# A change to a kernel

A Trainium2 kernel in Tile. Each change is traced through the code before it is run; then its result is given, and at the end why.

## The inputs

From the reference program:

~~~python
D_MODEL = 1024
BATCH = 1
SEQ = 256
DEPTH = 2
GRID_W = 64
CTX_LEN = 256
N_MIXERS = 4
Q_BLOCK = 128
ROPE_BASE = 10000.0
EPS = 1e-6
ADA_CHUNKS = 6
RET_HEADS = 4
RET_DK = D_MODEL // RET_HEADS
RET_DV = 2 * RET_DK
RET_CHUNK = 128
DIFF_HEADS = 8
DIFF_DH = D_MODEL // (2 * DIFF_HEADS)
DIFF_DV = 2 * DIFF_DH
NA_HEADS = 16
NA_DH = D_MODEL // NA_HEADS
NA_WIN_H = 8
NA_WIN_W = 16
MLA_HEADS = 16
MLA_Q_RANK = 256
MLA_KV_RANK = 128
MLA_NOPE = 64
MLA_ROPE = 32
MLA_V = 64
MLA_QK = MLA_NOPE + MLA_ROPE
FFN_HIDDEN = -(-8 * D_MODEL // (3 * 256)) * 256
HEAD_DIM = 64
ROT_DIM = HEAD_DIM // 4
ROPE_THETA = 500000.0
A_Q_HEADS = 8
A_KV_HEADS = 2
A_WINDOW = 128
B_GROUPS = ((128, 1), (512, 4), (2048, 16))
N_B_GROUPS = 3
B_HEADS_PER_GROUP = 4
D_FF = 4 * D_MODEL
PLE_DIM = 256
N_BRANCHES = 2
LN_EPS = 1e-5
DEEPNORM_ALPHA = (2 * DEPTH) ** 0.25
DEEPNORM_BETA = (8 * DEPTH) ** -0.25
A_Q_W = A_Q_HEADS * HEAD_DIM
A_KV_W = A_KV_HEADS * HEAD_DIM
B_W = B_HEADS * HEAD_DIM
def setup_inputs(seed=0):
    out = dict(first_inputs(seed))
    for name, value in second_inputs(seed + 1).items():
        if name != "x":
            out[name + "_2"] = value
    return out
def setup_inputs(seed=0):
    import zlib
    import numpy as np
    out = dict(_drawn_inputs(seed))
    spreads = {}
    factors = {'ret_norm_g': 8.0,
     'diff_q_norm_g': 8.0,
     'diff_k_norm_g': 8.0,
     'diff_lambda': 8.0,
     'diff_subln_g': 28.014,
     'b_gate_2': 8.0,
     'a_sink_2': 59.026,
     'w_branch_a_2': 3.319,
     'w_branch_b_2': 4.367,
     'b_ple_gate_2': 5.841}
    for name, (base, spread) in spreads.items():
        noise = np.random.default_rng([zlib.crc32(name.encode()), seed]).standard_normal(out[name].shape)
        drawn = base * np.exp(spread * noise) if base else spread * noise
        out[name] = __import__('jax').numpy.asarray(drawn.astype(out[name].dtype))
    for name, factor in factors.items():
        out[name] = (out[name] * factor).astype(out[name].dtype)
    return out
~~~

## The kernel

This version passes the check below. Parts that the changes do not touch are left out, as marked.

~~~python
import math
from contextlib import ExitStack
import concourse.bass as bass
import concourse.tile as tile
from concourse import bass_isa, mybir
from concourse._compat import with_exitstack
F32 = mybir.dt.float32
F32R = mybir.dt.float32r
BF16 = mybir.dt.bfloat16
AF = mybir.ActivationFunctionType
OP = mybir.AluOpType
AX = mybir.AxisListType
PSUM = bass.MemoryType.PSUM
D = 1024
RMS_EPS = 1e-6
LN_EPS = 1e-5
ALPHA = 4.0 ** 0.25
FFN = 2816
DFF = 4096
LAMBDA_INIT = 0.8 - 0.6 * math.exp(-0.3)
class Act:
    def __init__(self, hi, lo):
        self.hi, self.lo = hi, lo
@with_exitstack
def tile_blocks(ctx: ExitStack, tc: tile.TileContext, a, out, stop=None):
    nc = tc.nc
    pe, act, dve, pool = nc.tensor, nc.scalar, nc.vector, nc.gpsimd
    wp = ctx.enter_context(tc.tile_pool(name="weights", bufs=1))
    st = ctx.enter_context(tc.tile_pool(name="state", bufs=1))
    tp = ctx.enter_context(tc.tile_pool(name="temps", bufs=1))
    dr = ctx.enter_context(tc.tile_pool(name="dram", bufs=1, space=bass.MemoryType.DRAM))
    pp = ctx.enter_context(tc.tile_pool(name="psum", bufs=4, space=PSUM))
    SIZES = {"C0": 1024, "C1": 512, "P8": 2048, "P4": 1024, "D4": 1024, "G0": 1024, "G1": 1024}
# ... lines 34 to 37 left out
    def slot(tag, dt=F32R):
        return st.tile([128, SIZES[tag]], dt, tag=tag, name=tag)
    def t2(dt=F32):
        return tp.tile([128, 512], dt, tag="t2", name="t2", bufs=4)
    def tiny(n):
        if n > 8:
            return tp.tile([128, 16], F32, tag="tw", name="tw", bufs=2)[:, 0:n]
        return tp.tile([128, 8], F32, tag="ti", name="ti", bufs=20)[:, 0:n]
    def acc(rows=128, cols=512):
        return pp.tile([128, 512], F32, tag="acc", name="acc")[:rows, :cols]
    def sc(rows=128, cols=512):
        return pp.tile([128, 512], F32, tag="sc", name="sc", bufs=2)[:rows, :cols]
    def tr(cols=512):
        return pp.tile([128, 512], F32, tag="tr", name="tr", bufs=2)[:, :cols]
    def ta():
        return tp.tile([128, 512], F32, tag="ta", name="ta", bufs=4)
    def f(ap):
        return ap.bitcast(F32)
    def mm3(ps, lh, ll, rh, rl, start, stop):
        pe.matmul(ps, lh, rl, start=start, stop=False)
        pe.matmul(ps, lh, rh, start=False, stop=False)
        pe.matmul(ps, ll, rh, start=False, stop=stop)
    mhalf = st.tile([128, 8], F32, name="mhalf")
    pool.memset(mhalf, -0.5)
    act.activation(tiny(8), mhalf, AF.Tanh)
    cst = st.tile([128, 192], F32, name="cst")
    act.dma_start(cst, a["cst"])
    vec = st.tile([128, 224], F32, name="vec")
    nc.sync.dma_start(vec, a["vec"])
    row = st.tile([128, 280], F32, name="row")
    ident = cst[:, 0:128]
# ... lines 69 to 71 left out
    adab = vec[:, 16:112].rearrange("p (l c k) -> p l c k", l=2, c=6)
# ... lines 73 to 75 left out
    decay, qg, kg = row[:, 0:8], row[:, 8:72], row[:, 72:136]
    subg, sink = row[:, 136:264], row[:, 264:280]
# ... lines 78 to 85 left out
    def warm(n):
        z = slot("P4", F32)
        dve.memset(z[:, 0:512], 0.0)
        p = pp.tile([128, 512], F32, tag="acc", name="acc")
        for i in range(n):
            pe.matmul(p, z[:, 0:128], z[:, 0:512], start=True, stop=True)
    warm(5)
    def rsqrt(src, n, scale, eps):
        v = tiny(8)[:, :n]
        dve.tensor_scalar(v, src, scale, eps, op0=OP.mult, op1=OP.add)
        r = tiny(8)[:, :n]
        pool.tensor_tensor(r, v, mhalf[:, :n], op=OP.pow)
        return r
    def split(src, hi, lo):
        act.activation(hi, src, AF.Copy)
        dve.tensor_sub(lo, src, f(hi))
    def raw_units(src, kc, n):
        step = 1024 // n
        for k0 in range(0, kc, step):
            kk = min(step, kc - k0)
            r = wp.tile([128, 1024], F32, tag="raw", name="raw", bufs=3)[:, :kk * n]
            piece = src[:, k0:k0 + kk]
            if len(piece.shape) == 4:
                rv = r.rearrange("p (k s n) -> p k s n", k=kk, s=piece.shape[2])
                for i in range(piece.shape[2]):
                    nc.sync.dma_start(rv[:, :, i], piece[:, :, i])
            else:
                nc.sync.dma_start(r.rearrange("p (k n) -> p k n", n=n), piece)
            yield k0, kk, r
    bg, pace = [], [0.0, 120]
    def background(name, rate, jobs):
        bg.extend((name, rate, j) for j in jobs)
    def step():
        while bg:
            try:
                with tc.high_priority(offset=-pace[1]):
                    next(bg[0][2])
                return
            except StopIteration:
                bg.pop(0)
    def require(name):
        while any(b[0] == name for b in bg):
            step()
    def split_unit(r, n):
        h = wp.tile([128, 1024], F32R, tag="wh", name="wh", bufs=4)[:, :n]
        l = wp.tile([128, 1024], F32R, tag="wl", name="wl", bufs=4)[:, :n]
        split(r, h, l)
        return h, l
    def units(src, kc, n):
        for k0, kk, r in raw_units(src, kc, n):
            pace[0] = pace[0] + bg[0][1] if bg else 0.0
            while pace[0] >= 1:
                pace[0] -= 1
                step()
            h, l = split_unit(r, kk * n)
            hv, lv = h.rearrange("p (k n) -> p k n", n=n), l.rearrange("p (k n) -> p k n", n=n)
            yield k0, kk, hv, lv
    def rows_view(w):
        return w.rearrange("(k p) n -> p k n", p=128)
    def proj_tok(src, kc, tiles, n=512, t_outer=0):
        ps = [acc(cols=n) for _ in tiles]
        held = []
        for k0, kk, h, l in units(src, kc, n):
# ... lines 149 to 160 left out
    def run(g):
        r = None
        for r in g:
            pass
        return r
    def proj_feat(src, kc, n, x, t0, t1):
        ps = [acc(cols=t1 - t0) for _ in range(n // 128)]
        for k0, kk, h, l in units(src, kc, n):
            for i, p in enumerate(ps):
                for k in range(kk):
                    kg_ = k0 + k
                    w = slice(i * 128, (i + 1) * 128)
                    xh, xl = x.hi(kg_, t0, t1), x.lo(kg_, t0, t1)
                    mm3(p, h[:, k, w], l[:, k, w], xh, xl, kg_ == 0, kg_ == kc - 1)
        return ps
# ... lines 176 to 189 left out
    def ln_stats(xt):
        bs = tiny(12).rearrange("p (a b) -> p a b", a=2)
        for hf in range(2):
            dve.bn_stats(bs[:, hf], xt[:, hf * 512:(hf + 1) * 512])
        mv = tiny(2)
        dve.bn_aggr(mv, bs)
        return mv[:, 0:1], rsqrt(mv[:, 1:2], 1, 1.0, LN_EPS)
    def ln_rows(xt):
        mean, r = ln_stats(xt)
        nb = tiny(1)
        dve.scalar_tensor_tensor(nb, mean, -1.0, r, op0=OP.mult, op1=OP.mult)
        x0, x1 = xt[:, 0:512], xt[:, 512:1024]
        act.activation(x1, x1, AF.Identity, scale=r, bias=nb)
        dve.tensor_scalar(x0, x0, mean, r, op0=OP.subtract, op1=OP.mult)
        return [x0, x1]
    def turn(xn, c):
        ps = tr()
        for i in range(2):
            for t in range(2):
                o = ((c + i) % 4) * 128
                pe.transpose(ps[:, i * 256 + t * 128:i * 256 + t * 128 + 128], xn[t][(c + i) // 4][:, o:o + 128], ident)
        return ps.rearrange("p (c t) -> p c t", c=2)
    def affine(src, c, hi, lo, sc, sh):
        v = t2().rearrange("p (c t) -> p c t", c=2)
        act.activation(v[:, 0], src[:, 0], AF.Identity, scale=sc(c), bias=sh(c))
        dve.tensor_scalar(v[:, 1], src[:, 1], sc(c + 1), sh(c + 1), op0=OP.mult, op1=OP.add)
        split(v, hi, lo)
# ... lines 217 to 230 left out
    def proj_last(src, kc, tiles, epi, feat):
        ps = [[acc(), acc()] for _ in tiles] if len(tiles) == 2 else None
        assert ps or kc == 4
        def cols(k0, k1, n):
            return units(src[:, k0:k1, n * 512:(n + 1) * 512], k1 - k0, 512)
# ... lines 236 to 241 left out
        held = [list(cols(kc - 4, kc, n)) for n in range(2)]
        for t, (x, t0) in enumerate(tiles):
# ... lines 244 to 251 left out
            epi(t, p)
    def act256(hi, lo):
        hv, lv = hi.rearrange("p (c t) -> p c t", t=256), lo.rearrange("p (c t) -> p c t", t=256)
        x = Act(lambda k, a_, b_: hv[:, k, a_:b_], lambda k, a_, b_: lv[:, k, a_:b_])
        x.hv, x.lv = hv, lv
        x.quad = lambda k, col, hi: (hv if hi else lv)[:, k:k + 4, col:col + 128]
        return x
    def to_feat(s, hi, lo):
        pt = tr()
        for i in range(4):
            pe.transpose(pt[:, i * 128:(i + 1) * 128], s[:, i * 128:(i + 1) * 128], ident)
        split(pt.rearrange("p (c t) -> p c t", c=4), hi, lo)
    mods = [st.tile([128, 6, 8, 2], F32, name=f"mods{l}") for l in range(2)]
    tc_ = tiny(16)
    act.activation(tc_, cT, AF.Tanh, scale=0.5)
    sT = st.tile([128, 16], F32, name="sT")
    dve.scalar_tensor_tensor(sT, tc_, 1.0, cT, op0=OP.add, op1=OP.mult)
    dve.tensor_scalar(sT, sT, 0.5, None, op0=OP.mult)
    sTv = sT.rearrange("p (k s) -> p k s", s=2)
    sTh, sTl = [st.tile([128, 16], F32R, name=n_) for n_ in ("sTh", "sTl")]
    split(sT, sTh, sTl)
    sThv, sTlv = [t.rearrange("p (k s) -> p k s", s=2) for t in (sTh, sTl)]
    def ada_load(q):
        w = []
        for c in range(2):
            t = slot((("A2", "A3"), ("A4", "A5"), ("A6", "P8"), ("A2", "A3"))[q][c], F32).rearrange("p (k n) -> p k n", k=8)
            for k in (0, 4):
                nc.sync.dma_start(t[:, k:k + 4], rows_view(a["ada_w"][0])[:, k:k + 4, c * D + q * 256:c * D + q * 256 + 256])
            w.append(t)
        return w
    def ada_first(q, w):
        for c in range(2):
            ps = sc(rows=2, cols=256)
            for k0 in (0, 4):
                h, l = split_unit(w[c][:, k0:k0 + 4].rearrange("p k n -> p (k n)"), 1024)
                hv, lv = [t.rearrange("p (k n) -> p k n", n=256) for t in (h, l)]
                for k in range(4):
                    mm3(ps, sThv[:, k0 + k], sTlv[:, k0 + k], hv[:, k], lv[:, k], k0 + k == 0, k0 + k == 7)
            s = t2()[0:2, 0:256]
            act.activation(s, ps, AF.Copy)
            pt = tr(cols=4).rearrange("p (k s) -> p k s", s=2)
            for k in range(2):
                pe.transpose(pt[:, k], s[:, k * 128:(k + 1) * 128], ident[0:2, 0:2])
            dve.scalar_tensor_tensor(mods[0][:, c, q * 2:q * 2 + 2], pt, float(c),
                                     adab[:, 0, c, q * 2:q * 2 + 2].unsqueeze(2).to_broadcast([128, 2, 2]),
                                     op0=OP.add, op1=OP.add)
    def ada_cols(l, c, n, streams, gates=None, scratch=None):
        ac = [tp.tile([128, 256], F32, tag="ad", name="ad", bufs=2) for _ in streams]
        lo = c * D + n * 256
        if gates:
            for s in streams:
                nc.sync.dma_start(gates[s][:, n * 256:(n + 1) * 256], a["ada_b"][l, lo:lo + 256].partition_broadcast(128))
        for k0 in range(0, 8, 2):
            r = wp.tile([128, 512], F32, tag="rb", name="rb", bufs=2)
            rv = r.rearrange("p (k n) -> p k n", n=256)
            nc.sync.dma_start(rv, rows_view(a["ada_w"][l])[:, k0:k0 + 2, lo:lo + 256])
            for k in range(2):
                for s in streams:
                    w = sTv[:, k0 + k, s:s + 1]
                    if k0 + k == 0:
                        dve.tensor_scalar(ac[s], rv[:, k], w, None, op0=OP.mult)
                    else:
                        dve.scalar_tensor_tensor(ac[s], rv[:, k], w, ac[s], op0=OP.mult, op1=OP.add)
            yield
        for s in streams:
            rt = tp.tile([128, 256], F32, tag="ar", name="ar", bufs=1)
            pool.partition_all_reduce(rt, ac[s], 128, bass_isa.ReduceOp.add)
            if scratch is not None:
                nc.sync.dma_start(scratch[:, n * 256:(n + 1) * 256], rt[0:1])
                continue
            if gates:
                g = gates[s][:, n * 256:(n + 1) * 256]
                dve.tensor_add(g, g, rt)
                continue
            rv = rt.rearrange("p (k n) -> p k n", n=128)
            dve.tensor_tensor(rv, rv, ident.unsqueeze(1).to_broadcast([128, 2, 128]), op=OP.mult)
            m = tp.tile([128, 2], F32, tag="tb", name="tb", bufs=2)
            dve.tensor_reduce(m, rv, AX.X, OP.add)
            dve.scalar_tensor_tensor(mods[l][:, c, n * 2:n * 2 + 2, s], m, 1.0 if c in (1, 4) else 0.0,
                                     adab[:, l, c, n * 2:n * 2 + 2], op0=OP.add, op1=OP.add)
    def mod_fns(l, c, s):
        return (lambda k: mods[l][:, c + 1, k, s:s + 1]), (lambda k: mods[l][:, c, k, s:s + 1])
    def modulator(l, c, xs, acts):
        norm = {}
        def epi(t):
            norm[t] = rms_rows(xs[t])
        def feat(t):
            x, col, s = acts(t)
            feat_tile(norm[t], col, x, *mod_fns(l, c, s))
        return epi, feat
    def gated(xt, ps, gate, n):
        cs = slice(n * 512, (n + 1) * 512)
        t = t2()
        dve.tensor_tensor(t, ps, gate[:, cs], op=OP.mult)
        dve.tensor_add(xt[:, cs], xt[:, cs], t)
    ropeR_c = cb0[:, 0:512].rearrange("p (t d) -> p t d", t=2)
    ropeR_s = cb0[:, 512:1024].rearrange("p (t d) -> p t d", t=2)
    def act512(hh, hl):
        hv, lv = [[t.rearrange("p (c t) -> p c t", t=512) for t in ts] for ts in (hh, hl)]
        x = Act(lambda k, p, q: hv[k // 4][:, k % 4, p:q], lambda k, p, q: lv[k // 4][:, k % 4, p:q])
        x.pair = lambda k, col, hi: (hv if hi else lv)[k // 4][:, k % 4:k % 4 + 2, col:col + 256]
        x.quad = lambda k, col, hi: (hv if hi else lv)[k // 4][:, 0:4, col:col + 128]
        return x
# ... lines 355 to 384 left out
    log_gamma = st.tile([128, 8], F32, name="log_gamma")
    dve.tensor_scalar(log_gamma, decay, 0.0, None, op0=OP.min)
    dve.scalar_tensor_tensor(log_gamma, lg_p, -2.0, log_gamma, op0=OP.mult, op1=OP.add)
    ret_gh = st.tile([128, 16], F32, name="ret_gh")
    dve.tensor_scalar(ret_gh, ret_g, 0.5, None, op0=OP.mult)
    lg256, lg_neg = [st.tile([128, 8], F32, name=n_) for n_ in ("lg256", "lg_neg")]
    dve.tensor_scalar(lg256, log_gamma, 256.0, None, op0=OP.mult)
    dve.tensor_scalar(lg_neg, log_gamma, -1.0, None, op0=OP.mult)
    def mod_first(q):
        for s in range(2):
            sc, sh = mod_fns(0, 0, s)
            for k in (2 * q,):
                affine(xT[s][:, k:k + 2], k, h0.pair(k, s * 256, True), h0.pair(k, s * 256, False), sc, sh)
# ... lines 398 to 401 left out
    def ret_qk_src(h):
        return wqk[:, :, :, h * 256:(h + 1) * 256]
    def ret_decay(h):
        dt = slot("D4", F32).rearrange("p (j i) -> p j i", j=2)
        lf, lb = log_gamma[:, h:h + 1], log_gamma[:, 4 + h:5 + h]
        v2 = lambda t: t.rearrange("p (j i) -> p j i", j=2)
        u, v = t2(), t2()
        act.activation(u, cb1, AF.Exp, scale=lf, bias=lg256[:, h:h + 1])
        act.activation(v, cb1, AF.Exp, scale=lg_neg[:, 4 + h:5 + h], bias=lg256[:, 4 + h:5 + h])
        dve.tensor_tensor(dt[:, :, 0:256], v2(u), v2(v), op=OP.add)
        u, v = t2(), t2()
        dve.tensor_scalar(u, cb1, 0.0, lf, op0=OP.max, op1=OP.mult)
        dve.tensor_scalar(v, cb1, 0.0, lg_neg[:, 4 + h:5 + h], op0=OP.min, op1=OP.mult)
        dve.tensor_add(u, u, v)
        act.activation(dt[:, :, 256:512], v2(u), AF.Exp)
        for j in range(2):
            dg = dt[:, j, 256 + j * 128:384 + j * 128]
            dve.tensor_add(dg, dg, ident)
        return dt
# ... lines 421 to 439 left out
    def ret_in(h, g=None):
        qk, qkl = slot("A0"), slot("A1")
        qkv, qklv = [t.rearrange("p (c t) -> p c t", t=512) for t in (qk, qkl)]
        ret_qk(g or proj_tok(ret_qk_src(h), 8, tok4), qkv, qklv)
        vh, vl = [slot(t).rearrange("p (t d) -> p t d", t=4) for t in ("A2", "A3")]
        ps = run(proj_tok(wr[:, :, 2048 + h * 512:2560 + h * 512], 8, tok4))
        for t in range(4):
            split(ps[t], vh[:, t], vl[:, t])
        return qkv, qklv, vh, vl
# ... lines 449 to 463 left out
    def ret_gate(h):
        sg = slot("A6", F32).rearrange("p (c t) -> p c t", c=4)
        ps = proj_feat(wr[:, :, 4096 + h * 512:4608 + h * 512], 8, 512, h0, 0, 512)
        for c in range(4):
            th = t2()
            act.activation(th, ps[c], AF.Tanh, scale=0.5)
            dve.scalar_tensor_tensor(th, th, 1.0, ps[c], op0=OP.add, op1=OP.mult)
            act.activation(sg[:, c], th, AF.Copy, scale=ret_gh[:, h * 4 + c:h * 4 + c + 1])
        return sg
    def ret_av(loc, cro, vh, vl, sg, place):
# ... lines 474 to 505 left out
        return Act(lambda k, p, q: zv[:, k, p:q], lambda k, p, q: zlv[:, k, p:q])
    def ret_out(h, z, gates):
        xs = x_lat + x_ctx
        for n in range(2):
            src = wro[:, h * 4:h * 4 + 4, n * 512:(n + 1) * 512]
            ps = run(proj_tok(src, 4, [(z, t * 128) for t in range(4)]))
            for t in range(4):
                gated(xs[t], ps[t], gates[t // 2], n)
    first = proj_tok(ret_qk_src(0), 8, tok4)
    ada_first(0, w_first[0])
    for q in range(4):
# ... lines 517 to 520 left out
        mod_first(q)
        next(first)
        if q == 1:
            nc.sync.dma_start(cb1, a["ret_cst"][:, 0:512])
            nc.sync.dma_start(cb0, a["ret_cst"][:, 512:1536])
    gates = [slot("G0", F32), slot("G1", F32)]
    background("gate", 1, [ada_cols(0, 2, n, (0, 1), gates) for n in range(4)])
    background("ffn", 0.8, [ada_cols(0, c, n, (0, 1)) for c in (3, 4) for n in range(4)])
    pend = None
    for h in range(4):
        dt = ret_decay(h)
        qk, qkl, vh, vl = ret_in(h, first if h == 0 else None)
        loc, cro = ret_scores(qk, qkl, dt)
        if pend:
            require("gate")
        if pend and h < 3:
            ret_out(h - 1, pend, gates)
        sg = ret_gate(h)
        z = ret_av(loc, cro, vh, vl, sg, ("A0", "A1") if h == 3 else ("A4", "A5"))
        if h == 3:
            ret_out(2, pend, gates)
        pend = z
    require("ffn")
    x_all = x_lat + x_ctx
    h1 = act512([slot("H0"), slot("H1")], [slot("H2"), slot("H3")])
    epi, feat = modulator(0, 3, x_all, lambda t: (h1, t, t // 2))
    def gated_all(xs, gates, epi):
        def f_(t, ps):
            for n in range(2):
                gated(xs[t], ps[n], gates[t // 2], n)
            epi(t)
        return f_
    proj_last(wro[:, 12:16], 4, [(pend, t * 128) for t in range(4)], gated_all(x_all, gates, epi), feat)
    feat(3)
    def done(name, xs):
        if stop != name:
            return False
        for t, x in enumerate(xs):
            nc.sync.dma_start(out[t * 128:(t + 1) * 128], x)
        return True
    if done("ret", x_all):
        return
    def swiglu(l, x, ntok, cols, places, xs, gates, first_split, ends):
        w1, w2 = rows_view(a["ffn_w_in"][l]), rows_view(a["ffn_w_out"][l])
        per = 2048 // ntok
        nt = ntok // 128
        for part, (c0, c1) in enumerate(cols):
            hid = [None] * (c1 - c0)
            for c in range(c0, c1, 2):
                spans = [(0, ntok)]
                if first_split and c < 2 * first_split:
                    spans = [(0, ntok // 2), (ntok // 2, ntok)]
                if (c - c0) % per == 0:
                    th, tl = [slot(p).rearrange("p (c t) -> p c t", t=ntok) for p in places[(c - c0) // per]]
                held = [[(k0, kk, h, lo) for k0, kk, h, lo in units(w1[:, :, o + c * 128:o + c * 128 + 256], 8, 256)]
                        for o in (0, FFN)]
                for s in range(2):
                    i = (c - c0) % per + s
                    hid[c - c0 + s] = (th, tl, i)
                for p, q in spans:
                    ps = [[acc(cols=q - p) for _ in range(2)] for _ in range(2)]
                    for g in range(2):
                        for k0, kk, h, lo in held[g]:
                            for s in range(2):
                                w = slice(s * 128, s * 128 + 128)
                                for k in range(kk):
                                    mm3(ps[g][s], h[:, k, w], lo[:, k, w], x.hi(k0 + k, p, q), x.lo(k0 + k, p, q),
                                        k0 + k == 0, k0 + k == 7)
                    for s in range(2):
                        i = (c - c0) % per + s
                        u = t2()[:, 0:q - p]
                        act.activation(u, ps[0][s], AF.Tanh, scale=0.5)
                        dve.scalar_tensor_tensor(u, u, 1.0, ps[0][s], op0=OP.add, op1=OP.mult)
                        dve.scalar_tensor_tensor(u, u, 0.5, ps[1][s], op0=OP.mult, op1=OP.mult)
                        split(u, th[:, i, p:q], tl[:, i, p:q])
            require("gate")
            hx = Act(lambda k, p, q, hid=hid: hid[k][0][:, hid[k][2], p:q], lambda k, p, q, hid=hid: hid[k][1][:, hid[k][2], p:q])
            tiles = [(hx, t * 128) for t in range(nt)]
            last = part == len(cols) - 1
            if not last or nt > 2:
                c1_ = c1 - 4 if last else c1
                for n in range(2):
                    ps = run(proj_tok(w2[:, c0:c1_, n * 512:(n + 1) * 512], c1_ - c0, tiles))
                    for t in range(nt):
                        gated(xs[t], ps[t], gates[t // 2], n)
            if last:
                if nt > 2:
                    k_ = c1 - c0 - 4
                    hx = Act(lambda k, p, q, hx=hx: hx.hi(k + k_, p, q), lambda k, p, q, hx=hx: hx.lo(k + k_, p, q))
                    tiles, c0 = [(hx, t * 128) for t in range(nt)], c1 - 4
                epi, feat = ends()
                proj_last(w2[:, c0:c1], c1 - c0, tiles, gated_all(xs, gates, epi), feat)
                return feat
    gates = [slot("G0", F32), slot("G1", F32)]
    scratch = dr.tile([1, D], F32, name="gate_row")
    background("gate", 1, [ada_cols(0, 5, n, (0, 1), gates) for n in range(4)])
    background("mods", 1.3, [ada_cols(1, c, n, (0, 1)) for c in (0, 1) for n in range(4)])
    background("mods", 1.3, [ada_cols(1, 2, n, (0,), scratch=scratch) for n in range(4)])
    background("mods", 1.3, [ada_cols(1, c, n, (0,)) for c in (3, 4) for n in range(4)])
    hl1, hc1 = [None] * 2
    def l1_in():
        nonlocal hl1, hc1
        require("mods")
        hl1, hc1 = act256(slot("H0"), slot("H1")), act256(slot("H2"), slot("H3"))
        return modulator(1, 0, x_all, lambda t: ((hl1, hc1)[t // 2], t % 2, t // 2))
    feat = swiglu(0, h1, 512, [(0, 12), (12, 22)], [("A0", "A1"), ("A2", "A3"), ("A4", "A5")], x_all, gates, 1, l1_in)
    if done("L0", x_all):
        return
    lamv = tp.tile([128, 256], F32, tag="ad", name="ad", bufs=2)[:, 0:256]
    pool.dma_start(lamv, a["lam"].partition_broadcast(128))
    ropeD = tp.tile([128, 256], F32, tag="ar", name="ar", bufs=1)[:, 0:256]
    pool.dma_start(ropeD, a["diff_cst"])
    ropeD_c, ropeD_s = [ropeD[:, i * 128:(i + 1) * 128].rearrange("p (t d) -> p t d", t=2) for i in range(2)]
    prod = tp.tile([128, 256], F32, tag="ad", name="ad", bufs=2)[:, 0:128].rearrange("p (a d) -> p a d", a=2)
    lv = lamv.rearrange("p (a b d) -> p a b d", a=2, b=2)
    dve.tensor_tensor(prod, lv[:, :, 0], lv[:, :, 1], op=OP.mult)
    lsum = tiny(2)
    dve.tensor_reduce(lsum, prod, AX.X, OP.add)
    lexp = tiny(2)
    act.activation(lexp, lsum, AF.Exp)
    nlam = st.tile([128, 1], F32, name="nlam")
    dve.tensor_sub(nlam, lexp[:, 1:2], lexp[:, 0:1])
    dve.tensor_scalar(nlam, nlam, -LAMBDA_INIT, None, op0=OP.add)
    dve.tensor_scalar(subg, subg, 1.0 - LAMBDA_INIT, None, op0=OP.mult)
    def gain_tables(g, scale, tabs):
        gs = tp.tile([128, 256], F32, tag="ad", name="ad", bufs=2)[:, 0:64]
        dve.tensor_scalar(gs, g, scale, None, op0=OP.mult)
        dve.tensor_tensor(tabs[:, 0], ropeD_c, gs.unsqueeze(1).to_broadcast([128, 2, 64]), op=OP.mult)
        v = tabs[:, 1].rearrange("p t (r q d) -> p t r q d", r=2, q=2)
        c = ropeD_s.rearrange("p t (r q d) -> p t r q d", r=2, q=2)
        g4 = gs.rearrange("p (r q d) -> p r q d", r=2, q=2)
        for t in range(2):
            for q in range(2):
                dve.tensor_tensor(v[:, t, :, q], c[:, t, :, q], g4[:, :, 1 - q], op=OP.mult)
        return tabs
    tabs = slot("C1", F32).rearrange("p (i s t d) -> p i s t d", i=2, s=2, t=2)
    qtab = gain_tables(qg, 0.125, tabs[:, 0])
    ktab = gain_tables(kg, 1.0, tabs[:, 1])
    feat(3)
    wd = rows_view(a["diff_w_in"][0])
    tok2 = [(hl1, 0), (hl1, 128)]
    tokd = tok2 + [(hc1, 0), (hc1, 128)]
    def head_norm(ps, tab, t):
        u, v = t2(), t2()
        g3 = lambda x: x.rearrange("p (h d) -> p h d", h=8)
        act.activation(u, ps, AF.Square)
        ss = tiny(8)
        dve.tensor_reduce(ss, g3(u), AX.X, OP.add)
        r = rsqrt(ss, 8, 1.0 / 64, RMS_EPS)
        dve.tensor_tensor(g3(v), g3(ps), r.unsqueeze(2).to_broadcast([128, 8, 64]), op=OP.mult)
        if t is None:
            dve.tensor_tensor(g3(u), g3(v), kg.unsqueeze(1).to_broadcast([128, 8, 64]), op=OP.mult)
            return u
        w = t2()
        v5, w5 = [x.rearrange("p (h r q d) -> p h r q d", h=8, r=2, q=2) for x in (v, w)]
        s5 = tab[:, 1, t].rearrange("p (r q d) -> p r q d", r=2, q=2)
# ... lines 677 to 683 left out
    gates = [slot("G0", F32)]
# ... lines 685 to 691 left out
    def diff_q(n):
        for ps in proj_tok(wd[:, :, n * 512:(n + 1) * 512], 8, tok2):
            yield
        for t in range(2):
            tk = slice(t * 128, (t + 1) * 128)
            to_feat(head_norm(ps[t], qtab, t), qh[:, n * 4:n * 4 + 4, tk], ql[:, n * 4:n * 4 + 4, tk])
# ... lines 698 to 780 left out
    def weave(main, other, every=1):
        r, i = None, 0
        for r in main:
            i += 1
            if i % every == 0:
                next(other, None)
        return r
    run(diff_q(0))
# ... lines 789 to 792 left out
    kv1 = weave(diff_kv(1, ("A6", "P8"), ("A2", "A3")), att)
    run(att)
    o1 = [slot(t)[:, 0:1024].rearrange("p (h t) -> p h t", h=4) for t in ("H2", "H3")]
    att = diff_attend(1, kv1, *o1)
    od = Act(lambda k, p, q: (o0, o1)[k // 4][0][:, k % 4, p:q], lambda k, p, q: (o0, o1)[k // 4][1][:, k % 4, p:q])
    wdo = rows_view(a["diff_w_out"][0])
    epi, feat = modulator(1, 3, x_lat, lambda t: (h2, t, 0))
    epi = gated_all(x_lat, gates, epi)
    def diff_out():
        ps = [[acc() for _ in range(2)] for _ in range(2)]
        for half in range(2):
            held = []
            for n in range(2):
                for k0, kk, h, l in units(wdo[:, half * 4:half * 4 + 4, n * 512:(n + 1) * 512], 4, 512):
                    yield
                    held.append((n, half * 4 + k0, kk, h, l))
                    if not half:
                        for t in range(2):
                            out_mm(ps, t, held)
                        held = []
            if half:
                for t in range(2):
                    out_mm(ps, t, held)
                    if t:
                        feat(0)
                    epi(t, ps[t])
    def out_mm(ps, t, held):
        tk = (t * 128, t * 128 + 128)
        for n, k0, kk, h, l in held:
            for k in range(kk):
                mm3(ps[t][n], od.hi(k0 + k, *tk), od.lo(k0 + k, *tk), h[:, k], l[:, k], k0 + k == 0, k0 + k == 7)
    h2 = act256(slot("H0"), slot("H1"))
    g = diff_out()
    for i in range(9):
        next(att, None)
        if i % 2 == 0 and i < 8:
            next(g)
    run(att)
    run(g)
    feat(1)
    if done("diff", x_lat):
        return
    gates = [slot("G0", F32)]
    background("gate", 0.5, [ada_cols(1, 5, n, (0,), gates) for n in range(4)])
    hm = None
    def l2_in():
        nonlocal hm
        hm = act256(slot("H2"), slot("H3"))
        return (lambda t: None), (lambda t: feat_tile([x_lat[t][:, 0:512], x_lat[t][:, 512:1024]], t, hm))
    feat = swiglu(1, h2, 256, [(0, 22)], [("A0", "A3"), ("A1", "A4"), ("A2", "A5")], x_lat, gates, 0, l2_in)
    feat(1)
    if done("L1", x_lat):
        return
    m0, m1 = slot("C0", F32), slot("C1", F32)
    pool.dma_start(m0, a["masks"][:, 0:1024])
    pool.dma_start(m1, a["masks"][:, 1024:1536])
    mask_a = m0[:, 0:512].rearrange("p (t k) -> p t k", t=2)
    mask_b = [m0[:, 512:1024].rearrange("p (t k) -> p t k", t=2),
              m1[:, 0:256].unsqueeze(1).to_broadcast([128, 2, 256]),
              m1[:, 256:512].unsqueeze(1).to_broadcast([128, 2, 256])]
    gbh = st.tile([128, 2, 16], F32, name="gbh")
    dve.tensor_scalar(gbh, gate_b, 0.5, None, op0=OP.mult)
    xs = x_lat
    def gain(l, i):
        g, b = slot("X2", F32), slot("X3", F32)
        names = (("ln1_g_2", "ln1_b_2"), ("ln2_g_2", "ln2_b_2"))[i // 2]
        pool.dma_start(g, a[names[0]][l].partition_broadcast(128))
        pool.dma_start(b, a[names[1]][l].partition_broadcast(128))
        return g, b
    def post_norm(l, i, late=-150):
        g, b = gain(l, i)
        with tc.high_priority(offset=late):
            for t in range(2):
                dve.tensor_tensor(xs[t], xs[t], g, op=OP.mult)
                dve.tensor_add(xs[t], xs[t], b)
    for l in range(2):
# ... lines 869 to 875 left out
        for t in va_t + vb_t:
            pool.memset(f(t), 0.0)
        def va(kt, hl, kvh, odd):
            o = hl * 320 + kvh * 128 + (0 if odd else 64)
            return va_t[kt][:, o:o + 128]
        def vb_place(pair, arr):
            if pair < 4:
                return vb_t[pair // 2], arr * 384 + (pair % 2) * 192
            if pair == 4:
                return vb_t[2], arr * 192
            return vb_t[arr // 2], 1536 + (arr % 2) * 192
        def vb(kt, hl, head):
            t, o = vb_place(head // 2, kt * 2 + hl)
            o += (head % 2) * 64
            return t[:, o:o + 128]
        def rope(s, c0, nh, t):
            x = s[:, c0:c0 + nh * 64].rearrange("p (h d) -> p h d", d=64)
            uv = tp.tile([128, 256], F32, tag="ad", name="ad", bufs=2)
            u, v = [uv[:, i * 128:i * 128 + nh * 16].rearrange("p (h d) -> p h d", d=16) for i in range(2)]
            dve.tensor_tensor(u, x[:, :, 0:16], rope2_c[:, t].unsqueeze(1).to_broadcast([128, nh, 16]), op=OP.mult)
            for q in range(2):
                dve.tensor_tensor(v[:, :, q * 8:q * 8 + 8], x[:, :, 8 - q * 8:16 - q * 8],
                                   rope2_s[:, t, q * 8:q * 8 + 8].unsqueeze(1).to_broadcast([128, nh, 8]), op=OP.mult)
            dve.tensor_add(x[:, :, 0:16], u, v)
        def pairs_to_feat(srcs, npairs, dst, p0):
            for p in range(0, npairs, 2):
                m = min(2, npairs - p)
                ps = tr(cols=m * 256)
                for i in range(m):
                    for t in range(2):
                        pe.transpose(ps[:, i * 256 + t * 128:i * 256 + t * 128 + 128],
                                     srcs[t][:, (p + i) * 128:(p + i + 1) * 128], ident)
                split(ps.rearrange("p (c t) -> p c t", c=m), dst[0][:, p0 + p:p0 + p + m], dst[1][:, p0 + p:p0 + p + m])
        def v_split(ps, views):
            for src, hi, lo in views:
                split(src, hi, lo)
        def qkv(nb):
            for ps in proj_tok(wi[:, :, nb * 512:(nb + 1) * 512], 8, tokm):
# ... lines 914 to 965 left out
        def scores(q, k, base, qp, kp, mask, mx):
            s = ta().rearrange("p (t k) -> p t k", t=2)
            pr = slice(base, base + 64)
            for t in range(2):
                ps = sc(cols=256)
                tk = slice(t * 128, t * 128 + 128)
                mm3(ps, q[0][pr, qp, tk], q[1][pr, qp, tk], k[0][pr, kp], k[1][pr, kp], True, True)
                dve.tensor_tensor_reduce(out=s[:, t], in0=ps, in1=mask[:, t], scale=1.0, scalar=-3e38, op0=OP.add,
                                         op1=OP.max, accum_out=mx[:, t:t + 1])
            return s
        def probs_to_feat(s, hi, lo):
            ps = tr()
            for k in range(2):
                for t in range(2):
                    pe.transpose(ps[:, k * 256 + t * 128:k * 256 + t * 128 + 128], s[:, t, k * 128:k * 128 + 128], ident)
            split(ps, hi, lo)
# ... lines 982 to 985 left out
        def place():
            i = probs[0]
            probs[0] += 1
            if i % 2 == 0:
                probs[1] = slot(("H0", "H1")[(i // 2) % 2]).rearrange("p (u l n) -> p u l n", u=2, l=2)
            return probs[1][:, i % 2]
        def weigh(s, r, ps, v, first, last):
            dve.tensor_scalar(s[:, 0], s[:, 0], r[:, 0:1], None, op0=OP.mult)
            act.activation(s[:, 1], s[:, 1], AF.Copy, scale=r[:, 1:2])
            pt = place()
            probs_to_feat(s, pt[:, 0], pt[:, 1])
            for kt in range(2):
                ks = slice(kt * 256, kt * 256 + 256)
                mm3(ps, v(kt, 0), v(kt, 1), pt[:, 0, ks], pt[:, 1, ks], first and kt == 0, last and kt == 1)
        def attend_a():
            out = [None]
            def start(h):
                mx = tiny(2)
                return h, scores(qka, qka, (h % 2) * 64, h // 2, 4 + h // 4, mask_a, mx), mx
# ... lines 1005 to 1031 left out
            def start(n, g, mx):
                head = 4 * g + n
                return scores(qb, kb, (head % 2) * 64, head // 2, head // 2, mask_b[g], mx[:, g])
            def soft(ss, mx):
                nm = tiny(2)
                dve.tensor_reduce(nm, mx.rearrange("p g t -> p t g"), AX.X, OP.max, negate=True)
                sm = tiny(6).rearrange("p (g t) -> p g t", g=3)
                for g in range(3):
                    for t in range(2):
                        act.activation(ss[g][:, t], ss[g][:, t], AF.Exp, bias=nm[:, t:t + 1], accum_out=sm[:, g, t:t + 1])
                sd = tiny(2)
                dve.tensor_reduce(sd, sm.rearrange("p g t -> p t g"), AX.X, OP.add)
                r = tiny(2)
                dve.reciprocal(r, sd)
                return r
# ... lines 1047 to 1106 left out
        def epi(t, ps):
            for n in range(2):
                x = xs[t][:, n * 512:(n + 1) * 512]
                dve.scalar_tensor_tensor(x, x, ALPHA, ps[n], op0=OP.mult, op1=OP.add)
            rows[t] = ln_rows(xs[t])
        def feat(t):
            feat_tile(rows[t], t, hp, lambda c: lnv[:, l, 0, c:c + 1], lambda c: lnv[:, l, 1, c:c + 1])
# ... lines 1114 to 1176 left out
        def feat(t):
            if l == 0:
                feat_tile(rows[t], t, hm, lambda c: lnv[:, 0, 2, c:c + 1], lambda c: lnv[:, 0, 3, c:c + 1])
# ... lines 1180 to 1195 left out
    def feat(v):
        return v.reshape(-1, v.shape[-1] // 128, 128).transpose(2, 0, 1)
# ... lines 1198 to 1205 left out
    def rope2d(d):
        half, qt = d // 2, d // 4
        inv = np.power(f32(10000.0), -np.arange(qt, dtype=f32) / f32(qt)).astype(f32)
        cs, sn = [], []
        for p in (pos // 64, pos % 64):
            ang = (p.astype(f32)[:, None] * inv[None, :]).astype(f32).astype(np.float64)
            cs += [np.cos(ang), np.cos(ang)]
            sn += [-np.sin(ang), np.sin(ang)]
        return [tiles(np.concatenate(v, axis=1).astype(f32)) for v in (cs, sn)]
    def tiles(m):
        return m.reshape(2, 128, -1).transpose(1, 0, 2).reshape(128, -1)
# ... lines 1217 to 1230 left out
_OUTS = [((1, 256, 1024), 'float32')]
def kernel(**inputs):
# ... lines 1233 to 1239 left out
    for name, arr in _layouts(inputs).items():
        arrays[f"in_{name}_dram"] = arr
        aps[name] = nc.dram_tensor(f"in_{name}_dram", arr.shape, _mybir.dt.from_np(arr.dtype), kind="ExternalInput").ap()
    out = nc.dram_tensor("out_0_dram", (256, 1024), _mybir.dt.float32, kind="ExternalOutput").ap()
# ... lines 1244 to 1248 left out
~~~

## The check

Each version is built for the chip and then run in the instruction-level simulator with its race detector on. The run must end, and the outputs must be finite and agree with the reference within bounds. A version can fail by a data race, a semaphore race, a deadlock, NaN or inf, wrong values, a read of memory that it has not written, or a refusal by the build. The simulator fills memory that was never written with NaN and refuses most reads of bytes that still belong to an earlier tile. Tile gives a tile its slot at its first write; tiles of one tag take their slots in the order in which the code first writes them, while other ready work may be reordered; a deadlock over slots is found when the kernel is built.

## Change 1, to the kernel above

~~~diff
--- before.py
+++ after.py
@@ -112,14 +112,13 @@
             else:
                 nc.sync.dma_start(r.rearrange("p (k n) -> p k n", n=n), piece)
             yield k0, kk, r
-    bg, pace = [], [0.0, 120]
+    bg, pace = [], [0.0]
     def background(name, rate, jobs):
         bg.extend((name, rate, j) for j in jobs)
     def step():
         while bg:
             try:
-                with tc.high_priority(offset=-pace[1]):
-                    next(bg[0][2])
+                next(bg[0][2])
                 return
             except StopIteration:
                 bg.pop(0)
@@ -296,39 +295,38 @@
                                      adab[:, 0, c, q * 2:q * 2 + 2].unsqueeze(2).to_broadcast([128, 2, 2]),
                                      op0=OP.add, op1=OP.add)
     def ada_cols(l, c, n, streams, gates=None, scratch=None):
-        ac = [tp.tile([128, 256], F32, tag="ad", name="ad", bufs=2) for _ in streams]
-        lo = c * D + n * 256
+        ac = [tp.tile([128, 512], F32, tag="ad", name="ad", bufs=2) for _ in streams]
+        lo, cs = c * D + n * 512, slice(n * 512, (n + 1) * 512)
         if gates:
             for s in streams:
-                nc.sync.dma_start(gates[s][:, n * 256:(n + 1) * 256], a["ada_b"][l, lo:lo + 256].partition_broadcast(128))
-        for k0 in range(0, 8, 2):
+                nc.sync.dma_start(gates[s][:, cs], a["ada_b"][l, lo:lo + 512].partition_broadcast(128))
+        for k in range(8):
             r = wp.tile([128, 512], F32, tag="rb", name="rb", bufs=2)
-            rv = r.rearrange("p (k n) -> p k n", n=256)
-            nc.sync.dma_start(rv, rows_view(a["ada_w"][l])[:, k0:k0 + 2, lo:lo + 256])
-            for k in range(2):
-                for s in streams:
-                    w = sTv[:, k0 + k, s:s + 1]
-                    if k0 + k == 0:
-                        dve.tensor_scalar(ac[s], rv[:, k], w, None, op0=OP.mult)
-                    else:
-                        dve.scalar_tensor_tensor(ac[s], rv[:, k], w, ac[s], op0=OP.mult, op1=OP.add)
+            nc.sync.dma_start(r, a["ada_w"][l, k * 128:(k + 1) * 128, lo:lo + 512])
+            for s in streams:
+                w = sTv[:, k, s:s + 1]
+                if k == 0:
+                    dve.tensor_scalar(ac[s], r, w, None, op0=OP.mult)
+                else:
+                    dve.scalar_tensor_tensor(ac[s], r, w, ac[s], op0=OP.mult, op1=OP.add)
             yield
         for s in streams:
-            rt = tp.tile([128, 256], F32, tag="ar", name="ar", bufs=1)
-            pool.partition_all_reduce(rt, ac[s], 128, bass_isa.ReduceOp.add)
-            if scratch is not None:
-                nc.sync.dma_start(scratch[:, n * 256:(n + 1) * 256], rt[0:1])
-                continue
-            if gates:
-                g = gates[s][:, n * 256:(n + 1) * 256]
-                dve.tensor_add(g, g, rt)
-                continue
-            rv = rt.rearrange("p (k n) -> p k n", n=128)
-            dve.tensor_tensor(rv, rv, ident.unsqueeze(1).to_broadcast([128, 2, 128]), op=OP.mult)
-            m = tp.tile([128, 2], F32, tag="tb", name="tb", bufs=2)
-            dve.tensor_reduce(m, rv, AX.X, OP.add)
-            dve.scalar_tensor_tensor(mods[l][:, c, n * 2:n * 2 + 2, s], m, 1.0 if c in (1, 4) else 0.0,
-                                     adab[:, l, c, n * 2:n * 2 + 2], op0=OP.add, op1=OP.add)
+            for h in range(2):
+                cs = slice(n * 512 + h * 256, n * 512 + h * 256 + 256)
+                rt = tp.tile([128, 256], F32, tag="ar", name="ar", bufs=1)
+                pool.partition_all_reduce(rt, ac[s][:, h * 256:h * 256 + 256], 128, bass_isa.ReduceOp.add)
+                if scratch is not None:
+                    nc.sync.dma_start(scratch[:, cs], rt[0:1])
+                elif gates:
+                    dve.tensor_add(gates[s][:, cs], gates[s][:, cs], rt)
+                else:
+                    rv = rt.rearrange("p (k n) -> p k n", n=128)
+                    dve.tensor_tensor(rv, rv, ident.unsqueeze(1).to_broadcast([128, 2, 128]), op=OP.mult)
+                    m = tp.tile([128, 2], F32, tag="tb", name="tb", bufs=2)
+                    dve.tensor_reduce(m, rv, AX.X, OP.add)
+                    j = n * 4 + h * 2
+                    dve.scalar_tensor_tensor(mods[l][:, c, j:j + 2, s], m, 1.0 if c in (1, 4) else 0.0,
+                                             adab[:, l, c, j:j + 2], op0=OP.add, op1=OP.add)
     def mod_fns(l, c, s):
         return (lambda k: mods[l][:, c + 1, k, s:s + 1]), (lambda k: mods[l][:, c, k, s:s + 1])
     def modulator(l, c, xs, acts):
@@ -524,8 +522,9 @@
             nc.sync.dma_start(cb1, a["ret_cst"][:, 0:512])
             nc.sync.dma_start(cb0, a["ret_cst"][:, 512:1536])
     gates = [slot("G0", F32), slot("G1", F32)]
-    background("gate", 1, [ada_cols(0, 2, n, (0, 1), gates) for n in range(4)])
-    background("ffn", 0.8, [ada_cols(0, c, n, (0, 1)) for c in (3, 4) for n in range(4)])
+    background("gate", 1, [ada_cols(0, 2, n, (0, 1), gates) for n in range(2)])
+    background("ffn", 1.1, [ada_cols(0, c, n, (0, 1)) for c in (3, 4) for n in range(2)])
+    background("mods", 1.1, [ada_cols(1, 0, n, (0, 1)) for n in range(2)])
     pend = None
     for h in range(4):
         dt = ret_decay(h)
@@ -613,10 +612,10 @@
                 return feat
     gates = [slot("G0", F32), slot("G1", F32)]
     scratch = dr.tile([1, D], F32, name="gate_row")
-    background("gate", 1, [ada_cols(0, 5, n, (0, 1), gates) for n in range(4)])
-    background("mods", 1.3, [ada_cols(1, c, n, (0, 1)) for c in (0, 1) for n in range(4)])
-    background("mods", 1.3, [ada_cols(1, 2, n, (0,), scratch=scratch) for n in range(4)])
-    background("mods", 1.3, [ada_cols(1, c, n, (0,)) for c in (3, 4) for n in range(4)])
+    background("gate", 1, [ada_cols(0, 5, n, (0, 1), gates) for n in range(2)])
+    background("mods", 1, [ada_cols(1, 1, n, (0, 1)) for n in range(2)])
+    background("mods", 1, [ada_cols(1, 2, n, (0,), scratch=scratch) for n in range(2)])
+    background("mods2", 1, [ada_cols(1, c, n, (0,)) for c in (3, 4) for n in range(2)])
     hl1, hc1 = [None] * 2
     def l1_in():
         nonlocal hl1, hc1
@@ -626,12 +625,12 @@
     feat = swiglu(0, h1, 512, [(0, 12), (12, 22)], [("A0", "A1"), ("A2", "A3"), ("A4", "A5")], x_all, gates, 1, l1_in)
     if done("L0", x_all):
         return
-    lamv = tp.tile([128, 256], F32, tag="ad", name="ad", bufs=2)[:, 0:256]
+    lamv = tp.tile([128, 512], F32, tag="ad", name="ad", bufs=2)[:, 0:256]
     pool.dma_start(lamv, a["lam"].partition_broadcast(128))
     ropeD = tp.tile([128, 256], F32, tag="ar", name="ar", bufs=1)[:, 0:256]
     pool.dma_start(ropeD, a["diff_cst"])
     ropeD_c, ropeD_s = [ropeD[:, i * 128:(i + 1) * 128].rearrange("p (t d) -> p t d", t=2) for i in range(2)]
-    prod = tp.tile([128, 256], F32, tag="ad", name="ad", bufs=2)[:, 0:128].rearrange("p (a d) -> p a d", a=2)
+    prod = tp.tile([128, 512], F32, tag="ad", name="ad", bufs=2)[:, 0:128].rearrange("p (a d) -> p a d", a=2)
     lv = lamv.rearrange("p (a b d) -> p a b d", a=2, b=2)
     dve.tensor_tensor(prod, lv[:, :, 0], lv[:, :, 1], op=OP.mult)
     lsum = tiny(2)
@@ -643,7 +642,7 @@
     dve.tensor_scalar(nlam, nlam, -LAMBDA_INIT, None, op0=OP.add)
     dve.tensor_scalar(subg, subg, 1.0 - LAMBDA_INIT, None, op0=OP.mult)
     def gain_tables(g, scale, tabs):
-        gs = tp.tile([128, 256], F32, tag="ad", name="ad", bufs=2)[:, 0:64]
+        gs = tp.tile([128, 512], F32, tag="ad", name="ad", bufs=2)[:, 0:64]
         dve.tensor_scalar(gs, g, scale, None, op0=OP.mult)
         dve.tensor_tensor(tabs[:, 0], ropeD_c, gs.unsqueeze(1).to_broadcast([128, 2, 64]), op=OP.mult)
         v = tabs[:, 1].rearrange("p t (r q d) -> p t r q d", r=2, q=2)
@@ -796,6 +795,7 @@
     att = diff_attend(1, kv1, *o1)
     od = Act(lambda k, p, q: (o0, o1)[k // 4][0][:, k % 4, p:q], lambda k, p, q: (o0, o1)[k // 4][1][:, k % 4, p:q])
     wdo = rows_view(a["diff_w_out"][0])
+    require("mods2")
     epi, feat = modulator(1, 3, x_lat, lambda t: (h2, t, 0))
     epi = gated_all(x_lat, gates, epi)
     def diff_out():
@@ -833,7 +833,7 @@
     if done("diff", x_lat):
         return
     gates = [slot("G0", F32)]
-    background("gate", 0.5, [ada_cols(1, 5, n, (0,), gates) for n in range(4)])
+    background("gate", 0.5, [ada_cols(1, 5, n, (0,), gates) for n in range(2)])
     hm = None
     def l2_in():
         nonlocal hm
@@ -890,7 +890,7 @@
             return t[:, o:o + 128]
         def rope(s, c0, nh, t):
             x = s[:, c0:c0 + nh * 64].rearrange("p (h d) -> p h d", d=64)
-            uv = tp.tile([128, 256], F32, tag="ad", name="ad", bufs=2)
+            uv = tp.tile([128, 512], F32, tag="ad", name="ad", bufs=2)[:, 0:256]
             u, v = [uv[:, i * 128:i * 128 + nh * 16].rearrange("p (h d) -> p h d", d=16) for i in range(2)]
             dve.tensor_tensor(u, x[:, :, 0:16], rope2_c[:, t].unsqueeze(1).to_broadcast([128, nh, 16]), op=OP.mult)
             for q in range(2):
~~~

### Trace

1. The diff in order.
 - `pace`/`step`: the `tc.high_priority(offset=-pace[1])` wrapper is dropped, and `pace` has one element.
 - `ada_cols`: `ad` becomes [128, 512] (2 bufs) and a job covers 512 columns. It loads one k per `rb` tile and yields 8 times instead of 4. The tail makes two 256-column `rt` tiles (`ar`, 1 buf) per stream, and `mods` is indexed by `j = n*4 + h*2`.
 - Layer-0 background: `range(2)` jobs, rates 1.1, and `mods` (1, 0) moved up to here.
 - Second background: gate, `mods` (1, 1) and (1, 2), and a new name `mods2` for (1, 3) and (1, 4).
 - `lamv`, `prod`, `gs`, `uv`: widened `ad` tiles, then sliced.
 - `require("mods2")` is added before the `modulator(1, 3, ...)` of the diff output.
 - Last gate background: `range(2)`.

2. Indices of the new `ada_cols`. For n=0, columns are 0:512 with halves 0:256 and 256:512, so j = 0 and 2. For n=1, halves are 512:768 and 768:1024, so j = 4 and 6. `mods[l][:, c, j:j+2, s]` therefore covers 0..7 once. The load `a["ada_w"][l, k*128:(k+1)*128, lo:lo+512]` is [128, 512] and fits `r`. Row k*128+p at partition p is what `rows_view` gave. The gate bias load spans 512 columns, and the two adds use 256 each. `cs` is rebound only after its first use. `float`/`ident` operands keep their shapes. These close.

3. Does every `mods` entry still exist before its reader? (1, 0) and (1, 1) are named `mods` and are required in `l1_in`. (1, 2) goes to `scratch`, also under `mods`. (1, 3) and (1, 4) are read by `modulator(1, 3, ...)` in `feat`, after `require("mods2")`. Jobs run by the time they are needed, so this closes for data.

4. Small legality. `partition_all_reduce` now reads a slice of `ac`, [128, 256], the same size as before, in SBUF. `ad` grows by 1 KiB per buffer, 2 KiB per partition in all. The SBUF total cannot be formed from the printed lines, and the growth is small.

5. What outlives L0 now? Formerly all later jobs were `mods`, so `require("mods")` drained them before `lamv`. Now `mods2` stays in `bg`. Question: is a `mods2` job part-done when `lamv` and `prod` are written? A count is needed.
 - `step()` on StopIteration pops and loops, so a step that ends one job also makes the first yield of the next. Each job thus costs 8 steps, and its reduction tail is emitted only by the following step.
 - First backgrounds: 2+4+2 jobs, 64 yields. Units from head 0 to `require("gate")`: 8 + 8 = 16, plus that require, 17 steps. The remaining 40 units at 1.1 give 44, so 61. The printed `proj_last` holds 2 x 2 units, about 65. The queue is empty at about the start of L0.
 - L0: the gate jobs take 16 steps and `mods` takes 32, so step 49 starts `mods2`.
 - Units of `swiglu` before `ends()`: 11 pairs x 4 = 44, part 0 output 6 x 2 = 12, part 1 output 3 x 2 = 6, total 62. Then `proj_last` adds 4, about 66 steps. `mods2` stands at about 18 yields of 32: job 2 (c=4, n=0) has done k=0 and k=1.

6. How far does that depend on the unseen parts of `proj_tok` and `proj_last`? Little. If pacing had left `mods` unfinished, `require("mods")` would step until the last `mods` job is popped, and that same step starts `mods2` job 0. At the other end, all 32 yields plus a pop are needed to be free, 81 steps against about 66. At any count between, one `ac` of `mods2` is written and its `partition_all_reduce` is not yet emitted. A job boundary does not help, because the tail of a job is emitted by the step after its eighth yield.

7. Slots of `ad` (2). First writes in code order: `ac` of job 2 (k=0, earlier), `lamv`, `prod`, `gs`, `gs`, then `ac` of job 3. `ac` holds one slot, and `lamv` takes the other when job 1's `ac` is released. `prod` is the third. `dve.tensor_tensor(prod, lv[:, :, 0], lv[:, :, 1], op=OP.mult)` reads `lamv` while making the first write of `prod`, so `lamv` cannot be released first. `prod` must take the slot of `ac`.

8. Can `ac` be released ahead of code order? Its remaining k=2..7 updates need only `rb` tiles and `r` loads, and other ready work may be reordered. These updates could be pulled forward past `prod`. So the `ad` tag alone does not yet give a cycle.

9. The last reader of `ac` is `pool.partition_all_reduce(rt, ac[s][:, h * 256:h * 256 + 256], ...)`, which first writes `rt`, tag `ar`, bufs=1. In code order `ropeD` is first written before job 2's `rt`, by `pool.dma_start(ropeD, a["diff_cst"])`. So `rt` waits for the release of `ropeD`.

10. The release of `ropeD` needs its readers in `gain_tables`: `dve.tensor_tensor(tabs[:, 0], ropeD_c, gs...)`. These need `gs`, an `ad` tile first written after `prod`. The chain is `prod` waits for `ac`; `ac` waits for `rt`; `rt` waits for `ropeD`; `ropeD` waits for `gs`; `gs` waits for `prod`. It closes on itself, and reordering opens no link, since tags keep their first-write order. `lamv` offers no way out, by step 7.

11. Do the remaining places matter? `uv` in `rope` comes after all background work. `scratch` rows are complete before l1 ends. Removing the priority offset changes ordering preference only. None of these adds a fault.

12. Weighing: indices, shapes and the order of `mods` data hold. Letting `mods2` run past L0 leaves an `ad` tile open across `lamv`, `prod` and `ropeD`. The cycle over `ad` and `ar` follows from the written order on every schedule and is met while slots are given out at build time. A space refusal is unlikely for 2 KiB. The forecast is a deadlock.

Verdict before the run: it deadlocks (chance of passing: 5 in 100).

### Result

The version deadlocked.

~~~text
DeadlockException: Deadlock detected!
Tile ad_7233 (needed by I-7234, InstTensorTensor from kernel.py::635) is waiting for a slot of tag 'ad' (without tag= or offset=, a tile's tag is its name) of pool 'temps' (bufs=2); all of that tag's slots are held by ad_6964, ad_7229.
Tile ar_7500 (needed by I-7501, InstPartitionAllReduce from kernel.py::317) is waiting for a slot of tag 'ar' (without tag= or offset=, a tile's tag is its name) of pool 'temps' (bufs=1); all of that tag's slots are held by ar_7231.
Tile rb_7667 (needed by I-7668, InstDMACopy from kernel.py::305) is waiting for a slot of tag 'rb' (without tag= or offset=, a tile's tag is its name) of pool 'weights' (bufs=2); all of that tag's slots are held by rb_7513, rb_7546.
Tile G0_9233 (needed by I-9245, InstDMACopy from kernel.py::302) is waiting for a slot of tag 'G0' (without tag= or offset=, a tile's tag is its name) of pool 'state' (bufs=1); all of that tag's slots are held by G0_7282.
Tile acc_7430 (needed by I-7453, InstMatmult from kernel.py::57) is waiting for a slot of tag 'acc' (without tag= or offset=, a tile's tag is its name) of pool 'psum' (bufs=4); all of that tag's slots are held by acc_7292, acc_7293, acc_7428, acc_7429.
Tile wh_7670 (needed by I-7672, InstActivation from kernel.py::100) is waiting for a slot of tag 'wh' (without tag= or offset=, a tile's tag is its name) of pool 'weights' (bufs=4); all of that tag's slots are held by wh_7437, wh_7470, wh_7516, wh_7549.
Tile raw_7764 (needed by I-7765, InstDMACopy from kernel.py::113) is waiting for a slot of tag 'raw' (without tag= or offset=, a tile's tag is its name) of pool 'weights' (bufs=3); all of that tag's slots are held by raw_7665, raw_7698, raw_7731.
If the tiles on a line above must be live at the same time, raise bufs= for their tag or give some of them another tag.
  line 1244, in kernel: with _tile.TileContext(nc, schedule_with_timeline_sim=True) as tc:
~~~

## Trying a fix

Steps 5 to 10 hold: `ad_7233` is `prod`, kept out by the half-run `mods2` job's `ad_6964` and by `lamv`, `ad_7229`; `ar_7500` is that job's `rt`, waiting for `ropeD`, `ar_7231`. Finishing only that job before `lamv` closes its tiles and leaves later jobs for the attention part.

~~~diff
--- before.py
+++ after.py
@@ -123,4 +123,7 @@
             except StopIteration:
                 bg.pop(0)
+    def settle():
+        if bg:
+            run(bg.pop(0)[2])
     def require(name):
         while any(b[0] == name for b in bg):
@@ -626,4 +629,5 @@
     if done("L0", x_all):
         return
+    settle()
     lamv = tp.tile([128, 512], F32, tag="ad", name="ad", bufs=2)[:, 0:256]
     pool.dma_start(lamv, a["lam"].partition_broadcast(128))
~~~

`settle` runs the head job to its end, reductions included, and pops it without starting the next, so no `ac` is open across `lamv`, `prod`, `ropeD` and `gs`. The printed lines from there through `feat(3)` call no `units`. No tile is added. The remaining risks are a left-out user of `ad`, `ar` or `rb` in the attention part, and a race or value fault that the deadlock hid; both look small. Chance of passing: 87 in 100.

The patched version passed the check.

The run confirms that no ring is left over `ad` and `ar` and that none of the left-out lines feared in the forecast fails the check; the patched version was not run on a chip. The patch cures the fault and gives up the spreading of the head job's remaining loads over later units. By step 5's count one job follows it, not "later jobs".

## Why change 1 failed

The rule that decides is that tiles of one tag are first written in code order and that a slot stays held until the last access to its tile. The order is in the stated check; that a slot stays held is what the message's "all of that tag's slots are held by" lines report. Before the change, `require("mods")` in `l1_in` emptied `bg` before `lamv`, so every `ac` and `rt` had its last access earlier in the code than the tiles written there.

On a chip. The build stops while the instructions are being ordered, so no program exists and nothing reaches a chip.

The trace in hindsight. The forecast was right. Steps 7 to 9 and the ring closed in step 10 decided it. Step 6 holds: the step that pops the last `mods` job also starts the first `mods2` job, and after all 32 yields the last job is still open. The counts of about 65 and 66 in step 5 rest on left-out lines of `proj_tok` and `proj_last`; step 6 frees the result from them. Step 1 gives the rates of the layer-0 background as 1.1; its `gate` jobs keep rate 1, and the count in step 5 is not affected. The doubt about space is settled by the patched version, which keeps the wider `ad` tiles and passed.

To carry over. When background work is allowed to run past a point that used to drain it, check every tile written there against the tags its open jobs still hold, and follow each holder's last reader to the slot it needs.
